# A change to a kernel

A Trainium2 kernel in raw Bass. Each change is traced through the code before it is run; then its result is given, and at the end why.

## The inputs

From the reference program:

~~~python
D_MODEL = 1024
BATCH = 1
SEQ = 256
DEPTH = 2
FOX_HEADS = 4
FOX_HEAD_DIM = 64
MOBA_HEADS = 4
MOBA_HEAD_DIM = 64
MOBA_BLOCK = 256
MOBA_TOPK = 3
MOBA_Q_CHUNK = 32
MLA_HEADS = 8
MLA_NOPE_DIM = 64
MLA_ROPE_DIM = 32
MLA_V_DIM = 64
MLA_Q_RANK = 256
MLA_KV_RANK = 128
ROPE_THETA = 10000.0
T5_BUCKETS = 32
T5_MAX_DISTANCE = 128
Q_BLOCK = 128
D_FF = -(-8 * D_MODEL // (3 * 256)) * 256
RMS_EPS = 1e-6
FOX_W = FOX_HEADS * FOX_HEAD_DIM
MOBA_W = MOBA_HEADS * MOBA_HEAD_DIM
MLA_W = MLA_HEADS * MLA_V_DIM
MIX_WIDTH = FOX_W + MOBA_W + MLA_W
IN_SIZES = (FOX_W, FOX_W, FOX_W, FOX_HEADS, MOBA_W, MOBA_W, MOBA_W, MLA_Q_RANK, MLA_KV_RANK, MLA_ROPE_DIM)
IN_WIDTH = 3 * FOX_W + FOX_HEADS + 3 * MOBA_W + MLA_Q_RANK + MLA_KV_RANK + MLA_ROPE_DIM
DEPTH_2 = 4
CHUNK = 64
N_MIXERS = 3
NORM_EPS = 1e-6
N_SUBLAYER_NORMS = 6
HG_EXPAND = 128
HG_HEADS = D_MODEL // HG_EXPAND
HG_F_DIM = HG_HEADS * HG_EXPAND
HG_V_DIM = D_MODEL // HG_HEADS
HG_BLOCK = 16
HG_MID = HG_BLOCK // 2
def setup_inputs(seed=0):
    out = dict(first_inputs(seed))
    for name, value in second_inputs(seed + 1).items():
        if name != "x":
            out[name + "_2"] = value
    return out
def setup_inputs(seed=0):
    import zlib
    import numpy as np
    out = dict(_drawn_inputs(seed))
    spreads = {}
    factors = {}
    for name, (base, spread) in spreads.items():
        noise = np.random.default_rng([zlib.crc32(name.encode()), seed]).standard_normal(out[name].shape)
        drawn = base * np.exp(spread * noise) if base else spread * noise
        out[name] = __import__('jax').numpy.asarray(drawn.astype(out[name].dtype))
    for name, factor in factors.items():
        out[name] = (out[name] * factor).astype(out[name].dtype)
    return out
~~~

## The kernel

This version passes the check below. Parts that the changes do not touch are left out, as marked.

~~~python
from contextlib import ExitStack, contextmanager
import numpy as np
import concourse.bass as bass
from concourse import mybir
F32 = mybir.dt.float32
F32R = mybir.dt.float32r
U32 = mybir.dt.uint32
ALU = mybir.AluOpType
ACT = mybir.ActivationFunctionType
AXX = mybir.AxisListType.X
P = 128
S = 256
NT = S // P
D = 1024
KD = D // P
# ... lines 16 to 19 left out
UNIT = 2080
RING = 3
# ... lines 22 to 27 left out
ROPE = 32
# ... lines 29 to 55 left out
def constants():
# ... lines 57 to 65 left out
    half = ROPE // 2
# ... lines 67 to 93 left out
class Steps:
# ... lines 95 to 99 left out
    def step(self, name, sem=None, by=1):
        sem = sem or self.own
        key = sem.name
        self.count[key] = self.count.get(key, 0) + by
        if name:
            self.table[name] = (sem, self.count[key], tuple(i for i, _, _ in self.loops))
        return by
    def alias(self, other, name):
        self.table[other] = self.table[name]
    def sem_of(self, name):
        return self.table[name][0] if name in self.table else self.own
    def at(self, name, back=0):
        if name not in self.table:
            return 1
        sem, value, where = self.table[name]
        mine = {i: reg for i, reg, _ in self.loops}
        for i in where:
            if i not in mine:
                value += (self.trips[i] - 1) * self.per.get((i, sem.name), 0)
        if back:
            value -= back * self.per.get((self.loops[-1][0], sem.name), 0)
        for i in where:
            if i in mine:
                value = mine[i] * self.per.get((i, sem.name), 0) + value
        return value
    def units(self, value, which, ring=None):
        for i, reg, units in self.loops:
            value = reg * (16 * units[which] // ring if ring else units[which]) + value
        return value
# ... lines 129 to 134 left out
        before, r, n = dict(self.count), self.r, self.n
# ... lines 136 to 145 left out
def program(nc, A, out, table, per, trips):
    ctx = ExitStack()
    with ctx:
# ... lines 149 to 153 left out
        junk = sb("junk", [P, D], mybir.dt.bfloat16)
        raw = [sb(f"raw{i}", [P, UNIT]) for i in range(RING)]
        w_hi = [sb(f"w_hi{i}", [P, UNIT], F32R) for i in range(RING)]
# ... lines 157 to 161 left out
        ident = sb("ident", [P, P])
# ... lines 163 to 169 left out
        at = [0]
# ... lines 171 to 184 left out
        Yt = ctx.enter_context(nc.psum_tensor("Y", [P, NT, D], F32))
# ... lines 186 to 208 left out
        vector_step, gpsimd_step = sem("vector_step"), sem("gpsimd_step")
        unit_loaded = [sem(f"unit_loaded{i}") for i in range(RING)]
        job_loaded = [sem(f"job_loaded{i}") for i in range(RING)]
        job_summed = sem("job_summed")
        unit_rounded = sem("unit_rounded")
        unit_split = sem("unit_split")
        unit_multiplied = sem("unit_multiplied")
# ... lines 216 to 255 left out
        at[0] = 0
# ... lines 257 to 273 left out
        at[0] = 0
# ... lines 275 to 288 left out
        at[0] = 0
# ... lines 290 to 317 left out
        def folded(p):
            return p is not None and p[0] not in "MF" and p[1] in "ab"
# ... lines 320 to 324 left out
        def part_of(p):
            return 2 if unscaled(p) or modulated(p) else 4
        def modulated(p):
            return p in ("F0", "M1", "F1")
        def wide(p, tag):
            return folded(p) and tag in ("second", "loop")
        def unscaled(p):
            return folded(p) or p in UNSCALED_MIXERS
# ... lines 333 to 352 left out
        def _(sp):
            st = steps(sp, output_stored)
            def load(src, k=KD):
                slot = st.r % RING
# ... lines 357 to 359 left out
                sp.dma_start(shape3(raw[slot][:, 0:k * n], k) if k > 1 else raw[slot][:, 0:n], src)\
                    .then_inc(unit_loaded[slot], 16)
# ... lines 362 to 373 left out
            def ffn(p, wgu, wdn):
                def jobs(place):
                    for n, (what, i) in enumerate(jobs_of(p).get(place, ()), job_number(p, place, 0) or 0):
                        slot = n % RING
                        if n >= RING:
                            sp.wait_ge(job_summed, n - RING + 1)
# ... lines 380 to 390 left out
                def up(i):
                    load(wgu[:, bass.ds(i * CH + FF, CH)].rearrange("(k p) n -> p k n", p=P))
# ... lines 393 to 395 left out
                up(0)
                gate(1)
                up(1)
                down(0)
                if jobs_of(p):
                    for c in range(1, NCH - 1):
# ... lines 402 to 404 left out
                        up(c + 1)
                        down(c)
                    jobs(f"E{NCH - 1}")
                else:
                    with st.loop(p, NCH - 3, STEP_UNITS) as j:
                        gate(j + 2)
                        up(j + 2)
                        down(j + 1)
                    gate(NCH - 1)
                    up(NCH - 1)
# ... lines 415 to 476 left out
        def _(pe):
            st = steps(pe, tensor_step, {unit_multiplied.name: RING})
            pe.sem_inc(unit_multiplied, RING)
            def tokens_of(v):
                return v.rearrange("p t j -> p j t")
            def mm3(o, lh, ll, rh, rl, first, last):
# ... lines 483 to 490 stand in the diff
                slot = st.n % RING
                st.r += 1
                st.n += 1
                return w_hi[slot], w_lo[slot]
            def stationary(o, name, ready=None, kt=KD, halfway=None):
                hi, lo = unit()
                for c in range(2):
                    if halfway and c:
                        halfway()
                    for k in range(kt):
                        if ready and c == 0 and k % 4 == 0:
                            pe.wait_ge(vector_step, st.at(f"{ready}.h{NT - 1}.{k // 4}"))
                        s = slice(k * CH + c * P, k * CH + c * P + P)
# ... lines 504 to 506 left out
            def stationary_wide(banks, name, halfway=None):
                hi, lo = unit()
                for c in range(2):
                    if halfway and c:
                        halfway()
                    for k in range(KD):
                        s = slice(k * CH + c * P, k * CH + c * P + P)
# ... lines 514 to 516 left out
            def moving(os, name, n, lh, ll, kt, stride, halfway=None, by=lambda v: v):
                hi, lo = unit()
                for t in range(NT):
                    if halfway and t:
                        halfway()
                    for c, (o, w) in enumerate(os[t]):
                        for k in range(kt):
                            s = slice(k * stride + c * 512, k * stride + c * 512 + w)
# ... lines 525 to 527 left out
            def into_y(name, lh, ll, first, last):
                hi, lo = unit()
                for t in range(NT):
                    mm = into_y_tile(t, hi, lo, lh, ll, first, last)
                mm.then_inc(unit_multiplied, st.step(name, unit_multiplied))
            def into_y_tile(t, hi, lo, lh, ll, first, last, follower=None, halfway=None):
                for k in range(2):
# ... lines 535 to 550 stand in the diff
                    for i, (lh, ll) in enumerate(parts):
                        if t == 0:
                            units.append(unit())
                            st.r += between if i == 0 else 0
                        before(t, i)
# ... lines 556 to 562 stand in the diff
                    st.alias(f"{p}.y1", names[1])
            def idle_products(n, bank):
                for _ in range(n):
                    pe.matmul(bank[:, 0:P], ident[:, :], ones[:, :], start=True, stop=True)
            def turned_input(p, t, g):
                pe.wait_ge(vector_step, st.at(f"{input_of[p]}.x{t}.{g}"))
                for k in range(4 * g, 4 * g + 4):
                    mm = pe.transpose(turned_bank(p, t, k), x[:, t, k * P:k * P + P], ident[:, :])
                    if k % 2:
                        mm.then_inc(tensor_step, st.step(f"{p}.tr{t}.{k // 2}"))
            def spread_inverse(p, bank):
                pe.wait_ge(gpsimd_step, st.at(f"{p}.diagonal"))
                for t in range(NT):
# ... lines 576 to 594 stand in the diff
                    if name == "xn" and k % 4 == 0:
                        pe.wait_ge(vector_step, st.at(f"{p}.xn{t}.{k // 4}"))
                    elif k == 0:
                        pe.wait_ge(vector_step, st.at(f"{p}.{name}{t}"))
                    mm = pe.transpose(turned_bank(p, t, k), src[:, t, k * P:k * P + P], ident[:, :])
                    if k % n == n - 1:
                        mm.then_inc(tensor_step, st.step(f"{p}.tr{t}.{k // n}"))
            def first_pair(p, works, turned=False):
                if modulated(p):
# ... lines 604 to 606 left out
                    units = [unit()]
                    works[0][0](units[0], 0, p)
                    units.append(unit(True))
                    split = st.units(st.r + RING, 0)
                    works[1][0](units[1], 0, None, "rounded", range(KD // 2))
                    transposes(p, xn, 1)
                    works[1][0](units[1], 0, None, "rounded", range(KD // 2, KD))
                    pe.wait_ge(unit_split, split)
                    works[1][0](units[1], 0, None, "rest", range(KD))
                elif turned:
                    units = [unit(True)]
                    split = st.units(st.r + RING, 0)
                    pe.wait_ge(vector_step, st.at(f"{p}.lead.half"))
                    works[0][0](units[0], 0, p, None, range(KD // 2))
                    pe.wait_ge(unit_split, split)
                    works[0][0](units[0], 0, p, None, range(KD // 2, KD))
                    units.append(unit())
                    works[1][0](units[1], 0, None)
                else:
# ... lines 626 to 628 left out
                    for i, (work, name) in enumerate(works):
                        units.append(unit())
# ... lines 631 to 636 left out
            def by_tokens(o, n):
                def work(w, t, ready, part=None, ks=range(KD)):
                    hi, lo = w
                    out = o[:, t * n:t * n + n]
                    for k in ks:
                        if ready and k % part_of(ready) == 0:
                            pe.wait_ge(vector_step, st.at(f"{ready}.h{t}.{k // part_of(ready)}"))
                        s = slice(k * n, k * n + n)
                        rounded, rest = alternating(hi[:, s]), alternating(lo[:, s])
                        if part == "rounded":
                            pe.matmul(out, h_hi[:, k, t, :], rounded, start=k == 0, stop=False)
                            mm = pe.matmul(out, h_lo[:, k, t, :], rounded, start=False, stop=False)
                        elif part == "rest":
                            mm = pe.matmul(out, h_hi[:, k, t, :], rest, start=False, stop=k == KD - 1)
                        else:
                            mm = mm3(out, h_hi[:, k, t, :], h_lo[:, k, t, :], rounded, rest, k == 0, k == KD - 1)
                    return mm
                return work
            def stationary_half(o, w, c, name=None):
                hi, lo = w
                for k in range(KD):
                    s = slice(k * CH + c * P, k * CH + c * P + P)
# ... lines 659 to 661 left out
            def moving_half(o, w, t, name=None):
                hi, lo = w
                for k in range(KD):
                    s = slice(k * CH, k * CH + CH)
# ... lines 666 to 669 left out
            def ffn(p, after=lambda c: None):
                names = chunks_of(p)
                def body(tag, prev):
                    back = 1 if tag == "loop" else 0
                    if folded(p):
# ... lines 675 to 677 left out
                    if wide(p, tag):
                        stationary_wide(GATE_BANKS, f"{p}.{tag}.gate")
                        pe.wait_ge(vector_step, st.at(f"{p}.{prev}.up_joined", back))
                        stationary_wide(UP_BANKS, f"{p}.{tag}.up")
                    else:
                        stationary(B[0], f"{p}.{tag}.gate")
                        pe.wait_ge(vector_step, st.at(f"{p}.{prev}.{'up_joined' if folded(p) else 'mul'}", back))
                        stationary(B[1], f"{p}.{tag}.up")
# ... lines 686 to 691 left out
                (first_pair_folded if folded(p) else first_pair)\
                    (p, ((by_tokens(B[0], CH), f"{p}.first.gate"), (by_tokens(B[1], CH), f"{p}.first.up")))
                if folded(p):
# ... lines 695 to 702 left out
                for c in range(2):
                    for t in range(NT):
                        mm = pe.transpose(B[6][:, t * S + c * P:t * S + c * P + P],
                                          tmp[:, 2 * S + c * S + t * P:2 * S + c * S + t * P + P], ident[:, :])
                mm.then_inc(tensor_step, st.step(f"{p}.first.turned"))
                if folded(p):
                    pe.wait_ge(scalar_step, st.at(f"{p}.inverse.ev"))
                    stationary_wide(UP_BANKS, f"{p}.second.up")
                else:
                    stationary(B[1], f"{p}.second.up")
# ... lines 713 to 728 left out
            def mixer1(l):
                p = f"M{l}"
                first = st.r
                def take(e):
                    st.r = first + MIX_LOADS[l].index(e)
                    return unit()
                def at(e):
                    st.r = first + MIX_LOADS[l].index(e)
# ... lines 737 to 742 left out
                for t in range(NT):
                    pe.wait_ge(vector_step, st.at(f"{p}.latn{t}"))
                    for k in range(3):
                        mm = pe.transpose(B[4 + (k // 2)][:, (k % 2) * S + t * P:(k % 2) * S + t * P + P],
                                          lat[:, t, k * P:k * P + P], ident[:, :])
# ... lines 748 to 873 left out
                def sums(row_banks, column_bank):
                    pe.wait_ge(st.sem_of(f"{p}.acc1"), st.at(f"{p}.acc1"))
# ... lines 876 to 920 left out
            def hgrn(p):
                def stationary_unit(u, e, c):
                    if c:
                        pe.wait_ge(st.sem_of(f"{p}.{e}{c - 1}.ev"), st.at(f"{p}.{e}{c - 1}.ev"))
                    stationary(B[u], f"{p}.{e}{c}")
                def moving_unit(u, e, c, halfway=None):
                    if c:
                        pe.wait_ge(st.sem_of(f"{p}.{e}{c - 1}.ev"), st.at(f"{p}.{e}{c - 1}.ev"))
                    moving([[(B[u][:, t * CH:t * CH + CH], CH)] for t in range(NT)], f"{p}.{e}{c}", CH, h_hi, h_lo, KD, CH, halfway, alternating)
                def scores(c):
                    bi, bx, bs = (0, 2, 3) if c == 3 else (4, 6, 7)
                    if c == 3:
                        pe.wait_ge(st.sem_of(f"{p}.f3.ev"), st.at(f"{p}.f3.ev"))
                        idle_products(8, B[0])
                    pe.wait_ge(vector_step, st.at(f"{p}.qk{c}"))
                    if c == 3:
                        for e in "qfvg":
                            pe.wait_ge(st.sem_of(f"{p}.{e}3.ev"), st.at(f"{p}.{e}3.ev"))
# ... lines 939 to 941 left out
                    for h in range(2):
                        for t in range(NT):
                            ts = slice(t * P, t * P + P)
# ... lines 945 to 951 left out
                    for h in range(2):
                        mm = pe.transpose(B[bs][:, h * P:h * P + P], key_end[:, h, :], ident[:, :])
                    mm.then_inc(tensor_step, st.step(f"{p}.kst{c}"))
                    for i in range(4):
                        h, t = divmod(i, NT)
                        half = slice(i * P // 2, i * P // 2 + P // 2)
                        late = q_i[c % 2][:, h, t * P:t * P + P].rearrange("p (b two j) -> p b two j", two=2, j=HB)[:, :, 1, :]
                        pe.matmul(B[bo][:, half].rearrange("p (b j) -> p b j", j=HB), k_s[c % 2][:, h, t * P:t * P + P], late,
                                  start=True, stop=True)
                        pe.matmul(B[bx][:, half], key_32[:, i, :], query_32[:, i, :], start=True, stop=True)
# ... lines 962 to 986 left out
                def turn(g):
# ... lines 988 to 992 left out
                    for t in range(NT):
                        b = hgrn_bank(t, g)
                        for k in range(4 * g, 4 * g + 4):
                            mm = pe.transpose(B[b][:, (k % 4) * P:(k % 4) * P + P], ho[:, t, k * P:k * P + P], ident[:, :])
# ... lines 997 to 1021 left out
            def diff(p):
                units = {}
                def half(e, c):
                    b = B[{"q2": 1, "q3": 1, "q1": 1, "q0": 2, "k1": 2, "k2": 2, "v3": 2}.get(e, 0)]
                    if c == 0:
                        units[e] = unit()
                        before = {"k0": "v0", "q1": "v1", "k1": "q0", "v2": "k0", "q2": "q1", "k2": "k1", "q3": "q2",
                                  "k3": "v2", "v3": "k2"}.get(e)
                        if before:
                            pe.wait_ge(st.sem_of(f"{p}.{before}.ev"), st.at(f"{p}.{before}.ev"))
# ... lines 1032 to 1044 left out
                def turn(j):
# ... lines 1046 to 1051 left out
                    for k in range(t + 1):
                        mm = pe.transpose(B[6 if j < 12 else 2][:, (t + k) * P:(t + k) * P + P], dw[:, t, k * P:k * P + P], ident[:, :])
# ... lines 1054 to 1065 left out
                def turn_pair(u):
# ... lines 1067 to 1071 left out
                    for k in range(2):
                        for t in range(NT):
                            mm = pe.transpose(B[(7, 7, 0, 1)[u]][:, k * S + t * P:k * S + t * P + P],
                                              do[:, t, (2 * u + k) * P:(2 * u + k) * P + P], ident[:, :])
                    mm.then_inc(tensor_step, st.step(f"{p}.oT{u}"))
                def out_tile(u, t, halfway=None):
                    if t == 0:
                        units[u] = unit()
                        pe.wait_ge(vector_step, st.at(f"{p}.oh{u}"))
                        if u == 0:
                            pe.wait_ge(vector_step, st.at(f"{p}.m11"))
                    elif u == 0:
                        pe.wait_ge(vector_step, st.at(f"{p}.oh1"))
                        pe.wait_ge(scalar_step, st.at(f"{p}.pT11"))
# ... lines 1086 to 1092 stand in the diff
                half("q0", 0)
                spread_inverse(p, B[3])
                half("q0", 1)
                half("k0", 0)
                half("k0", 1)
# ... lines 1098 to 1100 left out
                for s in range(19):
                    for e in dense.get(s, ()):
                        half(e[0:2], "ab".index(e[2]))
# ... lines 1104 to 1125 left out
            def pooling(p):
# ... lines 1127 to 1141 left out
                hi, lo = unit()
                for g in POOL_ORDER:
# ... lines 1144 to 1146 left out
                    for c in range(2):
                        for k in range(2):
                            s = slice((2 * g + k) * CH + c * P, (2 * g + k) * CH + c * P + P)
# ... lines 1150 to 1167 left out
            def columns(name, n, b, src):
                pe.wait_ge(st.sem_of(f"{name}.loaded"), st.at(f"{name}.loaded"))
                st.apart()
                pe.transpose(B[b][:, 0:n], src[0:n, :], ident[0:n, 0:n]).then_inc(tensor_step, st.step(f"{name}.T"))
# ... lines 1172 to 1180 left out
            for t in range(NT):
                pe.wait_ge(scalar_step, st.at(f"M0.xn{t}"))
                for k in range(KD):
                    mm = pe.transpose(B[4 + 2 * t + k // 4][:, (k % 4) * P:(k % 4) * P + P], xn[:, t, k * P:k * P + P], ident[:, :])
# ... lines 1185 to 1188 left out
            st.r += RING
# ... lines 1190 to 1225 left out
        def _(act):
            st = steps(act, scalar_step)
            def hi(n):
                act.wait_ge(unit_loaded[st.r % RING], st.units(16 * (st.r // RING + 1), 0, RING))
                act.wait_ge(unit_multiplied, st.units(st.n + 1, 1))
# ... lines 1231 to 1236 stand in the diff
                st.apart()
                act.drain()
                act.activation(junk[:, 0:src.shape[-1]], src, ACT.Square, accum_out=stat[:, 0, i:i + 1]).then_inc(scalar_step, st.step(name))
            def boundary(post, p, prev=None, lead=0):
# ... lines 1241 to 1254 stand in the diff
                if modulated(p):
                    act.wait_ge(st.sem_of(f"{post}.y0"), st.at(f"{post}.y0"))
                    square(f"{post}.psq0", 4, Yt[:, 0, :])
                    act.wait_ge(vector_step, st.at(f"{prev}0"))
                    square(f"{p}.sq0", 0, x[:, 0, :])
                    act.wait_ge(st.sem_of(f"{post}.y1"), st.at(f"{post}.y1"))
                    square(f"{post}.psq1", 5, Yt[:, 1, :])
                    to_h(p, 0)
                    act.wait_ge(vector_step, st.at(f"{prev}1"))
                    square(f"{p}.sq1", 1, x[:, 1, :])
                    hi(lead)
                    if p[0] == "F":
                        hi(lead)
                    to_h(p, 1)
                    return
                for t in range(NT):
                    if post:
                        act.wait_ge(st.sem_of(f"{post}.y{t}"), st.at(f"{post}.y{t}"))
                        square(f"{post}.psq{t}", 4 + t, Yt[:, t, :])
                    if lead and t == 0:
                        hi(lead)
# ... lines 1276 to 1278 left out
                if p:
                    to_h(p, 0)
# ... lines 1281 to 1283 left out
                    if p[0] == "F":
                        hi(lead)
                    to_h(p, 1)
# ... lines 1287 to 1293 left out
            def to_h(p, t, a=None, b=None):
                a, b = gains(p) if a is None else (a, b)
                n = part_of(p)
                for g in range(KD // n):
                    act.wait_ge(tensor_step, st.at(f"{p}.tr{t}.{g}"))
                    if p == "M0":
                        act.wait_ge(vector_step, st.at(f"M0.ada0.{g}"))
                    for k in range(n * g, n * g + n):
                        i = act.activation(h_hi[:, k, t, :], turned_bank(p, t, k), ACT.Identity,
                                           scale=a(k), bias=b(k) if b else 0.0)
                    i.then_inc(scalar_step, st.step(f"{p}.hh{t}.{g}"))
            def ffn(p, lead, after=lambda c: None):
                def move_low(p, tag, which, banks):
                    for c in range(2):
                        mm = copy(low_part[:, c * S:c * S + S], B[banks[c]][:, S:2 * S])
                    mm.then_inc(scalar_step, st.step(f"{p}.{tag}.{which}_low"))
                def body(tag, prev, before=True):
                    if before:
                        hi(2 * D)
                        hi(KD * CH)
                    act.wait_ge(unit_multiplied, st.at(f"{p}.{tag}.gate"))
                    if folded(p) and before:
                        move_low(p, tag, "gate", GATE_BANKS)
# ... lines 1317 to 1322 stand in the diff
                        mm.then_inc(scalar_step, st.step(f"{p}.{tag}.silu"))
                    else:
                        act.activation(tmp[:, 0:2 * S], B[0], ACT.Silu).then_inc(scalar_step, st.step(f"{p}.{tag}.silu"))
                    hi(KD * CH)
                    if folded(p) and not before:
                        act.wait_ge(tensor_step, st.at(f"{p}.inverse"))
                        copy(inverse_row.rearrange("p (n two) -> p n two", two=2), alternating(B[2][:, 0:S])).then_inc(scalar_step, st.step(f"{p}.inverse.ev"))
                    if wide(p, tag):
                        act.wait_ge(unit_multiplied, st.at(f"{p}.{tag}.up"))
                        move_low(p, tag, "up", UP_BANKS)
# ... lines 1333 to 1337 left out
                    act.activation(a_hi[:, 0:2, :].rearrange("p a b -> p (a b)"), tmp[:, 2 * S:4 * S] if before else B[6], ACT.Copy)\
# ... lines 1339 to 1353 left out
                if folded(p):
                    act.wait_ge(vector_step, st.at(f"{p}.last.scaled"))
                act.activation(tmp[:, 0:2 * S], gate_scaled if folded(p) else B[0], ACT.Silu).then_inc(scalar_step, st.step(f"{p}.last.silu"))
                hi(2 * D)
                act.wait_ge(vector_step, st.at(f"{p}.last.mul"))
                act.activation(last_rows[0], tmp[:, 2 * S:4 * S], ACT.Copy)\
                    .then_inc(scalar_step, st.step(f"{p}.last.ahi"))
                if lead:
                    hi(lead)
# ... lines 1363 to 1369 left out
            def mixer1(l):
# ... lines 1371 to 1396 left out
                for k in range(3):
                    i = act.activation(a_hi[:, k, :], B[4 + k // 2][:, (k % 2) * S:(k % 2) * S + S], ACT.Copy,
# ... lines 1399 to 1449 left out
                def group_to_h(kind):
# ... lines 1451 to 1453 left out
                    for k in range(a // P, b // P):
                        i = act.activation(h_hi[:, k], shape3(B[group_banks(kind)[(k - a // P) // 2]][:, (k % 2) * S:(k % 2) * S + S], NT),
                                           ACT.Copy, scale=col[:, C_GROUP + k:C_GROUP + k + 1])
# ... lines 1457 to 1571 left out
            def diff(p):
# ... lines 1573 to 1575 left out
                def move_turned(j):
# ... lines 1577 to 1580 left out
                    s = slice(t * P, (2 * t + 1) * P)
# ... lines 1582 to 1632 left out
            def pooling(p):
# ... lines 1634 to 1654 left out
                for g in POOL_ORDER:
                    act.wait_ge(st.sem_of(f"{p}o.tr{g}"), st.at(f"{p}o.tr{g}"))
# ... lines 1657 to 1664 left out
            for dst, src in ((lat[0:32, 0, 0:4], A["t5_table"]), (ident[:, :], A["K_ident"]), (bucket[0:33, :], A["K_bucket"][0:33, :])):
                act.dma_start(dst, src).then_inc(t5_loaded, st.step("t5.loaded", t5_loaded, 16))
            act.wait_ge(tensor_step, st.at("c.T"))
            act.activation(col[:, C_C:C_C + KD], B[4][:, 0:KD], ACT.Silu).then_inc(scalar_step, st.step("c.col"))
# ... lines 1669 to 1680 left out
            st.r += RING
            hi(LEAD)
            to_h("M0", 0)
            hi(LEAD)
            to_h("M0", 1)
# ... lines 1686 to 1720 left out
        def _(dve):
            st = steps(dve, vector_step, {unit_split.name: RING})
            dve.sem_inc(unit_split, RING)
            flat = lambda v: v.rearrange("p a b -> p (a b)")
            def lo_part(a, b):
# ... lines 1726 to 1734 stand in the diff
            def lo(n):
                dve.wait_ge(unit_rounded, st.units(st.n + 1, 1))
                s = st.n % RING
                dve.tensor_tensor(w_lo[s][:, 0:n], raw[st.r % RING][:, 0:n], w_hi[s][:, 0:n].bitcast(F32),
                                          ALU.subtract).then_inc(unit_split, st.step("", unit_split))
# ... lines 1740 to 1753 left out
            def boundary(done, p, n=0, factor=1.0, lead=0):
                def post_norm(t):
                    dve.wait_ge(scalar_step, st.at(f"{done}.psq{t}"))
                    dve.wait_ge(st.sem_of(f"{done}.post"), st.at(f"{done}.post"))
                    if t:
                        dve.wait_ge(vector_step, st.at(f"{done}.x0"))
                    for c in range(2):
                        s = slice(c * 512, c * 512 + 512)
                        dve.scalar_tensor_tensor(halves(tmp[:, s]), Yt[:, t, s].rearrange("p (n two) -> p two n", two=2),
                                                 factor, halves(post[n][:, s]), ALU.mult, ALU.mult)
                    dve.drain()
                    dve.wait_ge(gpsimd_step, st.at(f"{done}.prs{t}"))
# ... lines 1766 to 1772 stand in the diff
                    for g in range(2):
# ... lines 1774 to 1789 stand in the diff
                    return
                post_norm(0)
                if modulated(p):
                    pre(p, 0)
                    post_norm(1)
                    to_h(p, 0)
                    pre(p, 1)
                    lo(lead)
                    to_h(p, 1)
# ... lines 1799 to 1802 left out
                if p:
                    dve.wait_ge(vector_step, st.at(f"{done}.x1"))
                    to_h(p, 0)
                    pre(p, 1)
                    lo(lead)
                    to_h(p, 1)
            def to_h(p, t, a=None, b=None):
                a, b = gains(p) if a is None else (a, b)
                for g in range(KD // part_of(p)):
                    to_h_part(p, t, g, a, b)
            def to_h_part(p, t, g, a=None, b=None):
# ... lines 1814 to 1819 left out
                    elif b:
                        for k in range(n * g, n * g + n):
                            ts(tmp[:, k * P:k * P + P], part(k), a(k), b(k))
                        dve.drain()
# ... lines 1824 to 1832 left out
            def ffn(p, lead, after=lambda c: None):
                def jobs(place):
                    for n, (what, i) in enumerate(jobs_of(p).get(place, ()), job_number(p, place, 0) or 0):
                        dve.wait_ge(job_loaded[n % RING], 16 * (n // RING + 1))
                        if n:
                            dve.wait_ge(job_summed, n)
                        v = job_raw[n % RING]
# ... lines 1840 to 1856 left out
                def join(tag, which, banks):
                    dve.wait_ge(scalar_step, st.at(f"{p}.{tag}.{which}_low"))
                    for c in range(2):
                        s = slice(c * S, c * S + S)
# ... lines 1861 to 1863 left out
                def scaled(tag):
                    if folded(p):
# ... lines 1866 to 1873 left out
                def body(tag, prev, before=True, c=0):
# ... lines 1875 to 1882 left out
                    dve.wait_ge(unit_multiplied, st.at(f"{p}.{tag}.up"))
                    if wide(p, tag):
                        join(tag, "up", UP_BANKS)
                    tt(halves(tmp[:, 2 * S:4 * S]), shuffled(tmp[:, 0:2 * S]), shuffled(gate_scaled if wide(p, tag) else B[1]), ALU.mult)\
                        .then_inc(vector_step, st.step(f"{p}.{tag}.mul"))
                    if folded(p) and not before:
# ... lines 1889 to 1912 left out
                dve.wait_ge(unit_multiplied, st.at(f"{p}.last.up"))
# ... lines 1914 to 1918 left out
                if lead:
                    lo(lead)
# ... lines 1921 to 1927 left out
            def mac(p, third, k, o):
                if k == 0:
                    dve.wait_ge(bias_loaded, st.at(f"{p}.bias{third}"))
                dve.wait_ge(unit_loaded[st.r % RING], st.units(16 * (st.r // RING + 1), 0, RING))
                dve.wait_ge(unit_split, st.units(st.r + RING, 0))
                dve.scalar_tensor_tensor(o, raw[st.r % RING][:, 0:ADA_W], col[:, C_C + k:C_C + k + 1], o,
                                                 ALU.mult, ALU.add).then_inc(unit_split, st.step(f"{p}.acc{third}", unit_split))
                st.r += 1
            def first_mac(k):
                dve.wait_ge(unit_loaded[st.r % RING], st.units(16 * (st.r // RING + 1), 0, RING))
                dve.wait_ge(unit_split, st.units(st.r + RING, 0))
                v, c = raw[st.r % RING][:, 0:ADA_W], col[:, C_C + k:C_C + k + 1]
# ... lines 1940 to 1962 left out
            def first_half_modulation(g):
# ... lines 1964 to 1968 left out
                dve.drain()
# ... lines 1970 to 1980 left out
            def gate_gain(p, g, rows, gains, banks):
                dve.wait_ge(tensor_step, st.at(rows))
                dve.wait_ge(st.sem_of(gains), st.at(gains))
# ... lines 1984 to 1989 left out
                def at(e):
                    st.r = first + MIX_LOADS[l].index(e)
# ... lines 1992 to 2154 left out
            def hgrn(p):
# ... lines 2156 to 2159 left out
                def forget(c):
# ... lines 2161 to 2165 left out
                    tt(halves_pair(hf), shuffled_pair(B[0]), halves_pair(spread(hgrn_row, slice(0, P))), ALU.mult).then_inc(vector_step, st.step(f"{p}.f{c}.ev"))
# ... lines 2167 to 2195 left out
                def products(c):
                    i = c % 2
                    dve.wait_ge(unit_multiplied, st.at(f"{p}.q{c}"))
                    tt(halves_pair(hq), shuffled_pair(B[1]), halves_pair(spread(hgrn_row, slice(0, P))), ALU.mult).then_inc(vector_step, st.step(f"{p}.q{c}.ev"))
# ... lines 2200 to 2288 left out
            def diff(p):
# ... lines 2290 to 2317 left out
                dve.drain()
# ... lines 2319 to 2330 left out
                def combine(j):
# ... lines 2332 to 2337 left out
                    dve.drain()
                    ts(dt1[:, j % 2, 0:w], dp[:, (i + 1) % 4, 0:w], dstat[:, 2, i + 1:i + 2], lam2[:, 5:6],
                       ALU.mult, ALU.mult)
                    dve.drain()
# ... lines 2342 to 2415 left out
            def lower_bounds_in():
                dve.wait_ge(scalar_step, st.at("W.col"))
                tt(mx, lb(0), lb(1), ALU.max)
                for i in (2, 3):
                    dve.drain()
                    tt(mx, mx, lb(i), ALU.max)
                dve.drain()
                for i in range(4):
                    tt(lb(i), lb(i), mx, ALU.subtract).then_inc(vector_step, st.step("lb.in"))
            def lower_bounds():
                dve.wait_ge(scalar_step, st.at("lb.exp"))
                tt(sm, lb(0), lb(1), ALU.add)
                for i in (2, 3):
                    dve.drain()
                    tt(sm, sm, lb(i), ALU.add)
                dve.drain()
                dve.reciprocal(mx, sm)
                dve.drain()
                for i in range(4):
                    tt(lb(i), lb(i), mx, ALU.mult)
                dve.drain()
                tt(sm, lb(0), lb(1), ALU.add)
                dve.drain()
                tt(sm, sm, lb(2), ALU.add)
                dve.drain()
                tt(sm, sm, lb(3), ALU.add)
                dve.drain()
# ... lines 2443 to 2445 left out
                dve.drain()
# ... lines 2447 to 2489 left out
        def _(pool):
# ... lines 2491 to 2500 left out
            def folded_rms(post, t):
                pool.wait_ge(scalar_step, st.at(f"{post}.psq{t}"))
                i = 4 + t
                pool.tensor_scalar(stat[:, 1, i:i + 1], stat[:, 0, i:i + 1], 1.0 / D, stat[:, 3, t:t + 1], ALU.mult, ALU.add)\
                    .then_inc(gpsimd_step, st.step(f"{post}.prs{t}.ms"))
                pool.wait_ge(gpsimd_step, st.at(f"{post}.prs{t}.ms"))
                pool.tensor_tensor(stat[:, 2, i:i + 1], stat[:, 1, i:i + 1], half_power[:, 0:1], ALU.pow)\
                    .then_inc(gpsimd_step, st.step(f"{post}.prs{t}"))
# ... lines 2509 to 2560 left out
            def mixer1(l):
# ... lines 2562 to 2588 left out
                for e in ("uq.ev", "uq.ev1"):
                    pool.wait_ge(st.sem_of(f"{p}.{e}"), st.at(f"{p}.{e}"))
                    st.apart()
                half = ROPE // 2
# ... lines 2593 to 2687 left out
            pool.memset(ones[:, :], 1.0).then_inc(gpsimd_step, st.step("half"))
# ... lines 2689 to 2691 left out
            pool.wait_ge(gpsimd_step, st.at("half"))
# ... lines 2693 to 2790 left out
~~~

## The check

Each version is built for the chip and then run in the instruction-level simulator with its race detector on. The run must end, and the outputs must be finite and agree with the reference within bounds. A version can fail by a data race, a semaphore race, a deadlock, NaN or inf, wrong values, a read of memory that it has not written, or a refusal by the build. The simulator fills memory that was never written with NaN and refuses most reads of bytes that still belong to an earlier tile.

## Change 1, to the kernel above

~~~diff
--- before.py
+++ after.py
@@ -483,8 +483,10 @@
                 pe.matmul(o, lh, rh, start=first, stop=False)
                 pe.matmul(o, lh, rl, start=False, stop=False)
                 return pe.matmul(o, ll, rh, start=False, stop=last)
-            def unit(rounded=False):
-                if rounded:
+            def unit(rounded=False, half=None):
+                if half:
+                    pe.wait_ge(scalar_step, st.at(f"{half}.lead.rounded"))
+                elif rounded:
                     pe.wait_ge(unit_rounded, st.units(st.n + 1, 1))
                 else:
                     pe.wait_ge(unit_split, st.units(st.r + 1 + RING, 0))
@@ -535,16 +537,12 @@
                     if halfway and k:
                         halfway()
                     for c in range(2):
-                        if follower and k == 1 and c == 0:
-                            turned_input(follower, 0, 0)
+                        if follower and k == 1:
+                            turned_input(follower, 0, c)
                         s = slice(k * D + c * 512, k * D + c * 512 + 512)
                         mm = mm3(B[4 + 2 * t + c], lh[:, k, t, :], ll[:, k, t, :],
                                  alternating(hi[:, s]), alternating(lo[:, s]), first and k == 0, last and k == 1)
                 return mm
-            def finish_pair(mm, name, follower):
-                mm.then_inc(unit_multiplied, st.step(name, unit_multiplied))
-                if follower:
-                    turned_input(follower, 0, 1)
             def into_y_pair(p, names, parts, first, last, before, between=0):
                 units = []
                 for t in range(NT):
@@ -556,7 +554,7 @@
                         follower = next_of.get(p) if last and t == 1 and i == 1 and unscaled(next_of.get(p)) else None
                         mm = into_y_tile(t, *units[i], lh, ll, first and i == 0, last and i == 1, follower)
                         if t:
-                            finish_pair(mm, names[i], follower)
+                            mm.then_inc(unit_multiplied, st.step(names[i], unit_multiplied))
                     if last and t == 0:
                         mm.then_inc(tensor_step, st.step(f"{p}.y0"))
                 if last:
@@ -576,19 +574,23 @@
                     mm = pe.matmul(bank[:, t * P:t * P + P], ones[:, :], inverse_diagonal[:, t * P:t * P + P], start=True, stop=True)
                 mm.then_inc(tensor_step, st.step(f"{p}.inverse"))
             def first_pair_folded(p, works):
-                units = [unit(), unit(True)]
-                split = st.units(st.r + RING, 0)
+                units = [unit(), unit(half=p)]
+                rounded, split = st.units(st.n, 1), st.units(st.r + RING, 0)
                 (gate, gate_name), (up, up_name) = works
                 gate(units[0], 0, p)
-                up(units[1], 0, None, "rounded")
+                up(units[1], 0, None, "rounded", range(KD // 2))
+                pe.wait_ge(unit_rounded, rounded)
+                up(units[1], 0, None, "rounded", range(KD // 2, KD - 2))
                 turned_input(p, 1, 0)
+                up(units[1], 0, None, "rounded", range(KD - 2, KD))
                 pe.wait_ge(vector_step, st.at(f"{p}.lead.half"))
                 up(units[1], 0, None, "rest", range(KD // 2))
                 turned_input(p, 1, 1)
                 gate(units[0], 1, p).then_inc(unit_multiplied, st.step(gate_name, unit_multiplied))
+                up(units[1], 1, None, None, range(KD // 2))
                 pe.wait_ge(unit_split, split)
                 up(units[1], 0, None, "rest", range(KD // 2, KD))
-                up(units[1], 1, None).then_inc(unit_multiplied, st.step(up_name, unit_multiplied))
+                up(units[1], 1, None, None, range(KD // 2, KD)).then_inc(unit_multiplied, st.step(up_name, unit_multiplied))
             def transposes(p, src, t, name="xn"):
                 for k in range(KD):
                     n = part_of(p)
@@ -1086,7 +1088,7 @@
                     follower = next_of[p] if t == 1 and u == 3 else None
                     mm = into_y_tile(t, *units[u], o_hi[u], o_lo[u], u == 0, u == 3, follower, halfway)
                     if t:
-                        finish_pair(mm, f"{p}.out{u}", follower)
+                        mm.then_inc(unit_multiplied, st.step(f"{p}.out{u}", unit_multiplied))
                     elif u == 3:
                         mm.then_inc(tensor_step, st.step(f"{p}.y0"))
                 first_pair_folded(p, ((by_tokens(B[0], CH), f"{p}.v0"), (by_tokens(B[1], CH), f"{p}.v1")))
@@ -1231,6 +1233,18 @@
                 act.activation(w_hi[st.n % RING][:, 0:n], raw[st.r % RING][:, 0:n], ACT.Copy).then_inc(unit_rounded, 1)
                 st.r += 1
                 st.n += 1
+            def hi_half(p, n, half):
+                if half == 0:
+                    act.wait_ge(unit_loaded[st.r % RING], st.units(16 * (st.r // RING + 1), 0, RING))
+                    act.wait_ge(unit_multiplied, st.units(st.n + 1, 1))
+                s = slice(half * n // 2, half * n // 2 + n // 2)
+                i = act.activation(w_hi[st.n % RING][:, s], raw[st.r % RING][:, s], ACT.Copy)
+                if half == 0:
+                    i.then_inc(scalar_step, st.step(f"{p}.lead.rounded"))
+                else:
+                    i.then_inc(unit_rounded, 1)
+                    st.r += 1
+                    st.n += 1
             def copy(out, in_, scale=1.0):
                 return act.activation(out, in_, ACT.Copy, scale=scale)
             def square(name, i, src):
@@ -1241,14 +1255,15 @@
                 if unscaled(p):
                     act.wait_ge(st.sem_of(f"{post}.y0"), st.at(f"{post}.y0"))
                     square(f"{post}.psq0", 4, Yt[:, 0, :])
-                    hi(lead)
+                    hi_half(p, lead, 0)
                     to_h(p, 0)
                     act.wait_ge(st.sem_of(f"{post}.y1"), st.at(f"{post}.y1"))
                     square(f"{post}.psq1", 5, Yt[:, 1, :])
+                    hi_half(p, lead, 1)
+                    hi(lead)
+                    to_h(p, 1)
                     act.wait_ge(vector_step, st.at(f"{prev}0.1"))
                     square(f"{p}.sq0", 0, x[:, 0, :])
-                    hi(lead)
-                    to_h(p, 1)
                     act.wait_ge(vector_step, st.at(f"{prev}1.1"))
                     square(f"{p}.sq1", 1, x[:, 1, :])
                     return
@@ -1317,6 +1332,7 @@
                         act.wait_ge(vector_step, st.at(f"{p}.{tag}.scaled"))
                         act.activation(tmp[:, 0:2 * S], gate_scaled, ACT.Silu).then_inc(scalar_step, st.step(f"{p}.{tag}.silu"))
                     elif folded(p):
+                        act.activation(junk[:, 0:1], ident[:, 0:1], ACT.Silu)
                         act.wait_ge(gpsimd_step, st.at(f"{p}.rs"))
                         for t in range(NT):
                             mm = act.activation(tmp[:, t * S:t * S + S], B[0][:, t * S:t * S + S], ACT.Silu, scale=stat[:, 2, t:t + 1])
@@ -1726,9 +1742,13 @@
                 s = st.n % RING
                 return dve.tensor_tensor(w_lo[s][:, a:b], raw[st.r % RING][:, a:b], w_hi[s][:, a:b].bitcast(F32), ALU.subtract)
             def lo_first(p, n):
-                dve.wait_ge(unit_rounded, st.units(st.n + 1, 1))
+                if unscaled(p):
+                    dve.wait_ge(scalar_step, st.at(f"{p}.lead.rounded"))
+                else:
+                    dve.wait_ge(unit_rounded, st.units(st.n + 1, 1))
                 lo_part(0, n // 2).then_inc(vector_step, st.step(f"{p}.lead.half"))
             def lo_second(n):
+                dve.wait_ge(unit_rounded, st.units(st.n + 1, 1))
                 lo_part(n // 2, n).then_inc(unit_split, st.step("", unit_split))
                 st.r += 1
                 st.n += 1
@@ -1766,7 +1786,7 @@
                     dve.scalar_tensor_tensor(x[:, t, :], tmp[:, :], stat[:, 2, 4 + t:5 + t], x[:, t, :], ALU.mult, ALU.add)\
                         .then_inc(vector_step, st.step(f"{done}.x{t}"))
                 def post_norm_halves(t):
-                    dve.wait_ge(scalar_step, st.at(f"{done}.psq{t}"))
+                    dve.wait_ge(st.sem_of(f"{done}.y{t}"), st.at(f"{done}.y{t}"))
                     dve.wait_ge(st.sem_of(f"{done}.post"), st.at(f"{done}.post"))
                     if t:
                         dve.wait_ge(vector_step, st.at(f"{done}.x0"))
@@ -1774,16 +1794,17 @@
                         s = slice(g * 512, g * 512 + 512)
                         dve.scalar_tensor_tensor(halves(tmp[:, s]), Yt[:, t, s].rearrange("p (n two) -> p two n", two=2),
                                                  factor, halves(post[n][:, s]), ALU.mult, ALU.mult)
-                        dve.drain()
-                        if g == 0:
-                            dve.wait_ge(gpsimd_step, st.at(f"{done}.prs{t}"))
+                    dve.drain()
+                    dve.wait_ge(gpsimd_step, st.at(f"{done}.prs{t}"))
+                    for g in range(2):
+                        s = slice(g * 512, g * 512 + 512)
                         dve.scalar_tensor_tensor(x[:, t, s], tmp[:, s], stat[:, 2, 4 + t:5 + t], x[:, t, s], ALU.mult, ALU.add)\
                             .then_inc(vector_step, st.step(f"{done}.x{t}.{g}"))
                     st.alias(f"{done}.x{t}", f"{done}.x{t}.1")
                 if unscaled(p):
                     post_norm_halves(0)
+                    lo_first(p, lead)
                     to_h(p, 0)
-                    lo_first(p, lead)
                     post_norm_halves(1)
                     to_h(p, 1)
                     lo_second(lead)
~~~

### Trace

1. The diff in order:
- `unit` gains `half`, waiting on `{p}.lead.rounded` (scalar_step).
- `into_y_tile` calls `turned_input(follower, 0, c)` for both c at k == 1. `finish_pair` goes, and its increments become inline.
- `first_pair_folded` waits in halves and splits the `up` products, which in `ffn` and `diff` land in B[1].
- `hi_half` is new. It rounds half of a unit: half 0 increments scalar_step, half 1 increments unit_rounded.
- ACT `boundary` uses `hi_half`, and moves `hi` and `to_h(p, 1)` before `sq0`.
- A Silu of `ident[:, 0:1]` into `junk[:, 0:1]` is added.
- `lo_first` and `lo_second` wait per half.
- `post_norm_halves` waits on y{t} instead of psq{t}, and batches its two products before one drain.
- DVE calls `lo_first` before `to_h(p, 0)`.

2. `unit(half=p)`. The gate unit is one index ahead and takes the default wait on unit_split. The up unit waits for `lead.rounded`. For lead = 2048, half 0 writes columns 0:1024, which are k = 0..3 at CH = 256. The PE reads only `range(KD // 2)` = k 0..3 of w_hi before `pe.wait_ge(unit_rounded, rounded)`. `st.units(st.n, 1)` is taken after both increments, so it equals the old `st.n + 1` evaluated before the increment. The count agrees.

3. Slot reuse in `hi_half`. Half 0 waits for unit_loaded and for unit_multiplied at st.n + 1, as `hi` does. Half 1 leaves st.n and st.r unchanged until its end, so those waits cover it. Only half 1 increments unit_rounded, once per unit. The count closes.

4. Could the new order deadlock? PE issues y0 after t = 0, then runs t = 1 to k == 1, where `turned_input(follower, 0, 0)` needs x0.0. DVE gives x0.0 after y0 and prs0. Pool gives prs0 after psq0, and ACT gives psq0 after y0. None of these needs y1. Next, DVE `lo_first` waits for `lead.rounded`, issued by ACT right after psq0. It needs the unit_multiplied of the out unit three back, and that increment precedes the last tile. ACT `hi_half(p, lead, 1)` follows y1, which PE signals before `first_pair_folded`. No cycle appears.

5. `turned_input(follower, 0, 1)` now sits before the c = 1 products of B[7]. It waits for x0.1, which follows both DVE reads of Yt[:, 0]. The map of `turned_bank` is left out, so its banks cannot be checked here.

6. The DVE halves. `lo_first` reads raw and w_hi columns 0:1024 after `lead.rounded`. `lo_second` waits for unit_rounded and reads 1024:2048. The PE reads low columns k 0..3 after `lead.half` and k 4..7 after `split`. The new `up(units[1], 1, None, None, range(KD // 2))` reads hi and lo for k 0..3 only, after `lead.half` and after `gate(units[0], 1, p)` has waited for every h1 part. The operands are ready.

7. What does that same call do to PSUM? In `by_tokens`, `out = o[:, t * n:t * n + n]` with o = B[1] and n = CH = 256. Thus t = 0 owns columns 0:256 and t = 1 owns 256:512. 512 fp32 are 2048 bytes, one bank, over the same partitions. The new sequence on B[1] is:
- t = 0 "rounded", k 0..3: k = 0 carries `start=k == 0`, setting the bits of columns 0:256.
- t = 0 "rounded", k 4..5, then k 6..7: accumulates.
- t = 0 "rest", k 0..3: accumulates, `stop=k == KD - 1` false.
- t = 1, k 0..3: `mm3(..., k == 0, ...)` issues its first matmul with start=True.
- t = 0 "rest", k 4..7, start=False.
- t = 1, k 4..7, start=False.

8. Is the t = 0 group finished when t = 1 starts? No: its "rest" products for k 4..7 are issued afterwards. The Trainium skill's page on PSUM states that a matmul with the first flag clears the written bits of the whole 2 KiB bank over the quadrants it writes, not only its own columns. So the t = 1 start clears the bits of columns 0:256. The data stays, but the k = 4 "rest" matmul into columns 0:256 finds clear bits and overwrites. k 5..7 then add to it.

9. The result for t = 0 is the sum over k 4..7 of h_hi times w_lo. All the h_hi·w_hi and h_lo·w_hi products are lost, as is the k 0..3 low part. A rounding residue stands where the full product should be, so `first.up` (and the second unit of the mixers using this function, such as `{p}.v1` in diff) is nearly zero for tokens 0..127. In the old order, t = 0 "rest" k 4..7 came before the t = 1 start, so the finished sum was never added to again. The t = 1 columns are correct: their bits stay set after k = 0. `gate` uses B[0], another bank, and does not disturb this.

10. PE issue order alone fixes this, since matmuls start and complete in program order. No semaphore timing changes it.

11. `post_norm_halves`. With psq{t} gone, the DVE product and the ACT square may both read Yt[:, t, :] after y{t}. They are two reads, so no byte is changed, but the skill's PSUM page counts two engines reading one bank and quadrant together as a collision. `prs{t}` is waited for only after the products. Nothing printed separates the reads, so a bank conflict is possible if the checker counts reads against reads.

12. The added Silu writes `junk[:, 0:1]` after the gate wait and before `{p}.rs`. `square(sq1)` writes junk earlier on ACT, with no drain between. The ScalarE queue is strict FIFO, and junk is never read in the printed code. The values are harmless; a detector might still object, a weaker suspicion. `ident` was loaded long before.

13. The batched products write tmp 0:512 and 512:1024, then drain, then scale: this closes. For t = 1 the wait on x0 remains.

14. Weighing: the cleared bits in B[1] are certain on every schedule and, by the page's account of the chip, destroy half of a projection's tokens with finite numbers. The concurrent reads of Yt are the rival, reported first only if read pairs are treated as conflicts. The forecast is finite but wrong outputs.

Verdict before the run: it gives wrong values (chance of passing: 4 in 100).

### Result

The version failed with a data race.

~~~text
PsumBankConflict: PSUM bank conflict (core 0): DVE READ(Y) and the earlier Activation READ(Y) both use PSUM bank 4, partitions 0-31, and nothing orders them: the earlier instruction is Activation instruction #444 and engine DVE is only synchronized with Activation instructions through #443.
Prior Instruction I-14205 : ACT Activation out=[dt.bfloat16@junk_set:[[1024, 128], [1, 1024]], dt.float32@stat_set+4:[[32, 128], [1, 1]]] in=[dt.float32@Y_set:[[2048, 128], [1, 1024]], 0, 1, 0] func=ActivationFunctionType.Square  update:S[scalar_step]++1
Current Instruction I-17150 : DVE TensorScalarPtr wait:S[vector_step]>=220 out=[dt.float32@tmp_set:[[1024, 128], [1, 512]]] in=[dt.float32@Y_set:[[2048, 128], [1, 2], [2, 256]], 1, dt.float32@post1_set:[[1024, 128], [1, 512]]] op0=AluOpType.mult reverse0=False op1=AluOpType.mult reverse1=False apply_transpose=False is_tensor_scalar_addr=False is_scalar_tensor_tensor=True is_tensor_tensor_scan=False negate_second_output=False 
~~~

## Trying a fix

Step 11 found the reported fault: with `psq{t}` gone from `post_norm_halves`, DVE I-17150 reads Y in PSUM bank 4 unordered with Activation #444 (I-14205), DVE being synchronized only through #443; the old wait orders them. Steps 7 to 9 found the early B[1] start, moved here; step 12's junk write gets a drain.

~~~diff
--- before.py
+++ after.py
@@ -588,7 +588,7 @@
                 turned_input(p, 1, 1)
                 gate(units[0], 1, p).then_inc(unit_multiplied, st.step(gate_name, unit_multiplied))
-                up(units[1], 1, None, None, range(KD // 2))
                 pe.wait_ge(unit_split, split)
                 up(units[1], 0, None, "rest", range(KD // 2, KD))
+                up(units[1], 1, None, None, range(KD // 2))
                 up(units[1], 1, None, None, range(KD // 2, KD)).then_inc(unit_multiplied, st.step(up_name, unit_multiplied))
             def transposes(p, src, t, name="xn"):
@@ -1333,4 +1333,6 @@
                         act.activation(tmp[:, 0:2 * S], gate_scaled, ACT.Silu).then_inc(scalar_step, st.step(f"{p}.{tag}.silu"))
                     elif folded(p):
+                        st.apart()
+                        act.drain()
                         act.activation(junk[:, 0:1], ident[:, 0:1], ACT.Silu)
                         act.wait_ge(gpsimd_step, st.at(f"{p}.rs"))
@@ -1787,5 +1789,5 @@
                         .then_inc(vector_step, st.step(f"{done}.x{t}"))
                 def post_norm_halves(t):
-                    dve.wait_ge(st.sem_of(f"{done}.y{t}"), st.at(f"{done}.y{t}"))
+                    dve.wait_ge(scalar_step, st.at(f"{done}.psq{t}"))
                     dve.wait_ge(st.sem_of(f"{done}.post"), st.at(f"{done}.post"))
                     if t:
~~~

The wait on `psq{t}` puts the Square's read of Y before the DVE products; Pool already needs it for `prs{t}`, so no cycle is added. In B[1] the first token group now ends before the second group's start clears the bits. No count changes. What remains is risk hidden until now: the left-out bank map behind the earlier `turned_input`, and the half-rounded unit where other mixers use `boundary`. Chance of passing: 80 in 100.

The patched version passed the check.

The run confirms that the patched version builds and passes; it was not run on a chip. The `psq{t}` wait cures the reported fault and gives up the overlap of the DVE products with the square. Moving the t = 1 call gives up its overlap with the wait on `split`; its two halves now run back to back. Neither the B[1] move nor the drain before the junk write was tested alone, so neither is proven. The body of `st.apart()` is left out, so the try's "No count changes" cannot be checked for that call from the printed code.

## Why change 1 failed

The rule comes from the Trainium skill's PSUM page: two engines may not access one bank and quadrant at once, reads against reads included. Before the change, the wait on `psq{t}` kept DVE's products behind ACT's square.

A chip could be harmed if the two reads overlap. The page measured ScalarE-read with VectorE-read raising `PSUM_COLLISION` on 20 of 20 executes, with colliding readers mostly getting wrong data. This kernel on a chip: not run.

The trace in hindsight. Step 11 found the pair, but left it "possible if the checker counts reads against reads". The PSUM page it cited already names ScalarE-read with VectorE-read as an error, and the message shows that the checker counts such a pair. Step 14 then ranked the B[1] fault first as certain, without comparing positions. The missing order is equally independent of schedule, and it is met earlier: the t = 1 `up` follows `gate(units[0], 1, p)`, which waits for h1 parts made after `post_norm_halves(0)` in the same boundary.

The bit-clearing fault of steps 7 to 9 follows from the code and the page, but its effect was not run by itself. The patched version lacks it, since both t = 1 `up` calls follow the last t = 0 "rest" products.

Step 12 left a detector's objection to the junk write as a weaker suspicion. The patched version puts `st.apart()` and `act.drain()` before it. Whether the checker would have objected without them is not run.

To carry over. When a wait on another engine's read of a PSUM tile is replaced by a wait on that tile's producer, check whether both engines now read the same bank and quadrant unordered. In PSUM, treat read against read by two engines as a conflict, and rank it against other faults by where each is reached.
